# A change to a kernel

A Trainium2 kernel in Tile. Each change is traced through the code before it is run; then its result is given, and at the end why.

## The inputs

From the reference program:

~~~python
D_MODEL = 1024
BATCH = 1
SEQ = 1024
DEPTH = 1
DEC_BATCH = 1
DEC_SEQ = 32
PAST_LEN = 256
CHUNK = 64
GLA_H = 6
GLA_DK = 32
GLA_DV = 64
GLA_RANK = 16
GLA_GATE_NORM = 16.0
HG_H = 5
HG_DK = 64
HG_DV = 64
ML_H = 5
ML_DK = 64
ML_DV = 64
ML_CONV = 4
D_MIX = GLA_H * GLA_DV + HG_H * HG_DV + ML_H * ML_DV
D_FF = 2816
FFN_CONV = 3
EPS = 1e-6
NEG_BIG = -1e30
SPLIT_SIZES = (GLA_H * GLA_DK, GLA_H * GLA_DK, GLA_H * GLA_DV, GLA_RANK, GLA_H * GLA_DV,
               HG_H * HG_DK, HG_H * HG_DK, HG_H * HG_DV, HG_H * HG_DV,
               ML_H * ML_DK, ML_H * ML_DK, ML_H * ML_DV, ML_H, ML_H, ML_H * ML_DV)
N_IN = sum(SPLIT_SIZES)
kernel_name = 'hybrid_gla_hgrn2_mlstm_stream_step'
_drawn_inputs = setup_inputs
def setup_inputs(seed: int = 0) -> dict:
    key = jax.random.key(seed)
    ks = jax.random.split(key, 32)
    def nrm(k, shape, s):
        return s * jax.random.normal(k, shape, jnp.float32)
    def gain(k, shape):
        return 1.0 + 0.05 * jax.random.normal(k, shape, jnp.float32)
    D = D_MODEL
    return {
        'x_prompt': nrm(ks[0], (BATCH, SEQ, D), 1.0),
        'x_sample': nrm(ks[1], (DEC_BATCH, DEC_SEQ, D), 1.0),
        'state_gla': nrm(ks[2], (DEPTH, DEC_BATCH, GLA_H, GLA_DK, GLA_DV), 0.5),
        'state_hgrn': nrm(ks[3], (DEPTH, DEC_BATCH, HG_H, HG_DK, HG_DV), 1.0),
        'state_mlstm_C': nrm(ks[4], (DEPTH, DEC_BATCH, ML_H, ML_DK, ML_DV), 0.1),
        'state_mlstm_n': nrm(ks[5], (DEPTH, DEC_BATCH, ML_H, ML_DK), 0.1),
        'state_mlstm_m': nrm(ks[6], (DEPTH, DEC_BATCH, ML_H), 1.0),
        'cache_mlstm_conv': nrm(ks[7], (DEPTH, DEC_BATCH, ML_CONV - 1, 2 * ML_H * ML_DK), 1.0),
        'cache_ffn_conv': nrm(ks[8], (DEPTH, DEC_BATCH, FFN_CONV - 1, 2 * D_FF), 1.0),
        'g_mix_pre': gain(ks[9], (DEPTH, D)),
        'g_mix_post': gain(ks[10], (DEPTH, D)),
        'g_ffn_pre': gain(ks[11], (DEPTH, D)),
        'g_ffn_post': gain(ks[12], (DEPTH, D)),
        'w_in': nrm(ks[13], (DEPTH, D, N_IN), D ** -0.5),
        'gla_w_gate': nrm(ks[14], (DEPTH, GLA_RANK, GLA_H * GLA_DK), GLA_RANK ** -0.5),
        'gla_b_gate': nrm(ks[15], (DEPTH, GLA_H * GLA_DK), 0.1),
        'hgrn_lb': nrm(ks[16], (DEPTH, HG_H * HG_DK), 0.1),
        'ml_conv_w': nrm(ks[17], (DEPTH, ML_CONV, 2 * ML_H * ML_DK), ML_CONV ** -0.5),
        'ml_conv_b': nrm(ks[18], (DEPTH, 2 * ML_H * ML_DK), 0.01),
        'ml_b_i': nrm(ks[19], (DEPTH, ML_H), 0.1),
        'ml_b_f': jnp.linspace(3.0, 6.0, ML_H, dtype=jnp.float32)[None, :] + nrm(ks[20], (DEPTH, ML_H), 0.1),
        'g_head': gain(ks[21], (DEPTH, D_MIX)),
        'w_out': nrm(ks[22], (DEPTH, D_MIX, D), D_MIX ** -0.5),
        'ffn_w_up': nrm(ks[23], (DEPTH, D, 2 * D_FF), D ** -0.5),
        'ffn_conv_w': nrm(ks[24], (DEPTH, FFN_CONV, 2 * D_FF), FFN_CONV ** -0.5),
        'ffn_conv_b': nrm(ks[25], (DEPTH, 2 * D_FF), 0.01),
        'ffn_w_down': nrm(ks[26], (DEPTH, D_FF, D), D_FF ** -0.5),
    }
def setup_inputs(seed=0):
    import zlib
    import numpy as np
    out = dict(_drawn_inputs(seed))
    spreads = {}
    factors = {'ml_conv_b': 2.765, 'ffn_conv_b': 6.807}
    for name, (base, spread) in spreads.items():
        noise = np.random.default_rng([zlib.crc32(name.encode()), seed]).standard_normal(out[name].shape)
        drawn = base * np.exp(spread * noise) if base else spread * noise
        out[name] = __import__('jax').numpy.asarray(drawn.astype(out[name].dtype))
    for name, factor in factors.items():
        out[name] = (out[name] * factor).astype(out[name].dtype)
    return out
~~~

## The kernel

This version passes the check below. Parts that the changes do not touch are left out, as marked.

~~~python
from contextlib import ExitStack
import numpy as np
import concourse.bass as bass
import concourse.tile as tile
from concourse import mybir
from concourse._compat import with_exitstack
F32 = mybir.dt.float32
F32R = mybir.dt.float32r
BF16 = mybir.dt.bfloat16
I32 = mybir.dt.int32
AF = mybir.ActivationFunctionType
ALU = mybir.AluOpType
PSUM = bass.MemoryType.PSUM
DRAM = bass.MemoryType.DRAM
D = 1024
SEQ = 1024
DEC = 32
NTOK = SEQ + DEC
DFF = 2816
NF = DFF // 128
EPS = 1e-6
GROUPS = [(0, 384, 0), (384, 384, 0), (768, 256, 32)]
FGROUPS = [(0, 512, 32), (512, 512, 0)]
LEVELS = [32, 16, 8, 4, 2, 1]
HEADS = []
# ... lines 26 to 29 left out
SPREAD = [
# ... lines 31 to 37 left out
PLANE = [0, 1, 2, 3, 8, 10, 4, 6, 5, 7, 9]
TILES = [(0, 4), (4, 6), (6, 8), (8, 11)]
SPREADQ = [
# ... lines 41 to 47 left out
HCOL = [64 * (0, 2, 1, 3, 4)[i] for i in range(5)]
TC = dict(schedule_with_timeline_sim=True)
IN_NAMES = ["xp", "xs", "w_feat", "w_tok", "w_out", "w_up", "w_dn", "vecs", "gcols", "grows", "wg",
            "mconv", "mcache", "fconv", "fcache", "s_gh", "s_c", "s_m", "rowb", "masks", "cf"]
OUTS = [
# ... lines 53 to 57 left out
def body(ctx: ExitStack, tc: tile.TileContext, a: dict):
    nc = tc.nc
    act, dve, pool, pe, sp = nc.scalar, nc.vector, nc.gpsimd, nc.tensor, nc.sync
    def bc(ap, n):
        return ap.broadcast_to([*ap.shape[:-1], n]) if ap.shape[-1] == 1 else ap
    def mm3(ps, lh, rh, first, last):
        pe.matmul(ps, lh[0], rh[0], start=first, stop=False)
        pe.matmul(ps, lh[0], rh[1], start=False, stop=False)
        pe.matmul(ps, lh[1], rh[0], start=False, stop=last)
    def split(hi, lo, src, eng=None, heng=None):
        if heng is None:
            act.copy(hi, src)
        else:
            heng.tensor_copy(hi, src)
        (eng or pool).tensor_tensor(lo, src, hi.bitcast(F32), op=ALU.subtract)
    def tanh(out, in_, scale):
        act.activation(out, in_, AF.Tanh, scale=scale)
    dr = ctx.enter_context(tc.tile_pool(name="dr", bufs=1, space=DRAM))
    cp = ctx.enter_context(tc.tile_pool(name="cp", bufs=1))
    psb = ctx.enter_context(tc.tile_pool(name="psb", bufs=3, space=PSUM))
    mxs = ExitStack()
    mx = mxs.enter_context(tc.tile_pool(name="mx", bufs=1, side="left"))
    psm = mxs.enter_context(tc.tile_pool(name="psm", bufs=2, space=PSUM))
    pfs = ExitStack()
    pf = pfs.enter_context(tc.tile_pool(name="pf", bufs=1, side="left"))
    p1s = ExitStack()
    p1 = p1s.enter_context(tc.tile_pool(name="p1", bufs=1, side="right"))
    qkb_d = dr.tile([8, 128, 3, 4, 128], F32, name="qkb_d")
    qkbs_d = dr.tile([128, 3, 4, DEC], F32, name="qkbs_d")
    mqk_d = dr.tile([8, 128, 6, 128], F32, name="mqk_d")
    mqks_d = dr.tile([128, 6, DEC], F32, name="mqks_d")
    a_d = dr.tile([8, 2, 320], F32, name="a_d")
    as_d = dr.tile([1, 160], F32, name="as_d")
    v_d = dr.tile([NTOK, 1024], F32, name="v_d")
    g_d = dr.tile([NTOK, 1024], F32, name="g_d")
    cat_d = dr.tile([NTOK, 1024], F32, name="cat_d")
    x2_d = dr.tile([NTOK, 1024], F32, name="x2_d")
    def xsrc(t0, n):
        return a["xp"][t0:t0 + n, :] if t0 < SEQ else a["xs"][t0 - SEQ:t0 - SEQ + n, :]
    x_in = {}
    def load_x(u):
        n = 128 if u < 8 else DEC
        x = p1.tile([128, 1024], F32, tag="x", name=f"x{u}", bufs=3)
        sp.dma_start(x[:n], xsrc(128 * u, n))
        return x
    x_in[0] = load_x(0)
    def const(name, shape, dt=F32, src=None):
        t = cp.tile(shape, dt, name=name)
        if src is not None:
            sp.dma_start(t, src)
        return t
# ... lines 109 to 111 left out
    for _h in range(2):
        wraw[0, _h] = p1.tile([128, 4, 256], F32, tag="wr", name=f"wt0_0_{_h}r", bufs=3)
# ... lines 114 to 123 left out
    rowb = const("rowb_sb", [128, 2], F32, a["rowb"])
    ident = const("ident", [128, 128])
    pool.memset(ident, 0.0)
    pool.affine_select(out=ident, in_=ident, compare_op=ALU.not_equal, fill=1.0, base=0,
                       pattern=[[-1, 128]], channel_multiplier=1)
    mhalf = const("mhalf", [128, 16])
    pool.memset(mhalf, -0.5)
    pool.memset(halo, 0.0)
    mlast = const("mlast", [128, 1])
    dve.memset(mlast, 0.0)
# ... lines 134 to 147 left out
    oml = const("oml", [128, 4])
    dve.tensor_scalar(oml, lb, -1.0, 1.0, op0=ALU.mult, op1=ALU.add)
    def rstd_of(out, ss, n, cols, width):
        pool.tensor_scalar(out, ss, 1.0 / width, EPS, op0=ALU.mult, op1=ALU.add)
        pool.tensor_tensor(out, out, mhalf[:n, :cols], op=ALU.pow)
    Ld = [mx.tile([128, 4, 128], F32, name=f"Ld{i}") for i in range(2)]
    Qz = [mx.tile([128, 11, 64], F32, name=f"Qz{i}") for i in range(2)]
    qz = mx.tile([128, 11, 128], F32, name="qz")
    kt2 = mx.tile([128, 2, 512], F32, name="kt2")
    mqz = mx.tile([128, 5, 128], F32, name="mqz")
    kw2 = mx.tile([128, 2, 5, 64], F32, name="kw2")
    vm = [mx.tile([128, 5, 65], F32, name=f"vm{i}") for i in range(1)]
    def mixer_zeros():
        for t in (*Ld, *Qz, qz):
            dve.memset(t, 0.0)
        for t in (kt2, mqz, kw2, P):
            pool.memset(t, 0.0)
        for t in vm:
            pool.memset(t, 1.0)
    mi = psm.tile([128, 2, 256], F32, name="mi", bufs=1)
    turn = [0]
    def small(*shape):
        turn[0] ^= 1
        w = int(np.prod(shape))
        t = mi[:, turn[0], :w]
        return t if len(shape) == 1 else t.rearrange("p (a b) -> p a b", b=shape[1])
    gh = mx.tile([128, 1024], F32, name="gh")
    sp.dma_start(gh, a["grows"][2:3, :].broadcast_to([128, 1024]))
    cols_of, dcs_of = {}, {}
    HSET = (2, 0, 4, 5)
    VGD = (lambda b, h: b > 0, lambda b, h: True, lambda b, h: True)
    pws, wo, KA = ExitStack(), [], 3
    wo_pool = []
    def out_weights(pool_, ks):
        h, l = (pool_.tile([128, len(ks), 1024], F32R, name=f"wo{t}{ks[0]}") for t in "hl")
        for i, k in enumerate(ks):
            r = wo_pool[0].tile([128, 1024], F32, tag="wor", name=f"wor{k}", bufs=3)
            sp.dma_start(r, a["w_out"][k])
            split(h[:, i], l[:, i], r, dve if k % 2 else pool)
            wo.append((h[:, i], l[:, i]))
    def units_of(g):
        t0, pl, sl = GROUPS[g]
        us = [(t0 // 128 + i, 128 * i, 128) for i in range(pl // 128)]
        if sl:
            us.append((8, pl, sl))
        return us
    def norm_tiles(g):
        T = GROUPS[g][1] + GROUPS[g][2]
        return (p1.tile([128, 8, T], F32R, tag="xh", name=f"xh{g}"),
                p1.tile([128, 8, T], F32R, tag="xl", name=f"xl{g}"))
    xn_of = {}
    def scale_x(g):
        for (u, off, n) in units_of(g):
            x = x_in.pop(u, None)
            x = load_x(u) if x is None else x
            if g == 0:
                jk = mx.tile([128, 1024], BF16, tag=("gt", "cat", "qkb")[u], name=f"jk{u}", bufs=1)
            else:
                jk = p1.tile([128, 1024], BF16, tag="jk", name=f"jk{u}", bufs=1)
            ss = p1.tile([128, 1], F32, tag="ss", name=f"ss{u}", bufs=2)
            act.activation(jk[:n], x[:n], AF.Square, accum_out=ss[:n])
            rs = p1.tile([128, 1], F32, tag="rs", name=f"rs{u}", bufs=2)
            rstd_of(rs[:n], ss[:n], n, 1, 1024)
            dve.tensor_scalar(x[:n], x[:n], rs[:n], None, op0=ALU.mult)
            xn_of[u] = x
            yield
    def norm_group(g, xh, xl):
        for (u, off, n) in units_of(g):
            x = xn_of[u]
            for hf in range(2):
                ps = psb.tile([128, 4, 128], F32, tag="big", name=f"xt{u}{hf}")
                for k in range(4):
                    c = 512 * hf + 128 * k
                    pe.transpose(ps[:, k, :n], x[:n, c:c + 128], ident[:n, :n])
                xg = p1.tile([128, 4, 128], F32, tag="xg", name=f"xg{u}{hf}", bufs=2)
                dve.tensor_tensor(xg[:, :, :n], ps[:, :, :n],
                                  gcols[:, 4 * hf:4 * hf + 4].unsqueeze(2).broadcast_to([128, 4, n]), op=ALU.mult)
                split(xh[:, 4 * hf:4 * hf + 4, off:off + n], xl[:, 4 * hf:4 * hf + 4, off:off + n], xg[:, :, :n],
                      dve if g == 0 or not hf else pool)
            yield
    def weights(src, pool_, name, shape, tags=("wr", "wh", "wl"), bufs=(3, 4), eng=None, raw=None, heng=None):
        r = raw
        if r is None:
            r = pool_.tile(shape, F32, tag=tags[0], name=f"{name}r", bufs=bufs[0])
            sp.dma_start(r, src)
        h = pool_.tile(shape, F32R, tag=tags[1], name=f"{name}h", bufs=bufs[1])
        l = pool_.tile(shape, F32R, tag=tags[2], name=f"{name}l", bufs=bufs[1])
        split(h, l, r, eng, heng)
        return h, l, r
    def out_units(g, dst, dst_s, rng, src, smp_off=None, rows=slice(0, 128)):
        t0, pl, sl = GROUPS[g]
        u0, nu = t0 // 128, pl // 128
        sp.dma_start(dst[(slice(u0, u0 + nu), rows) + rng].rearrange("u p n -> p u n"),
                     src[rows, :pl].rearrange("p (u n) -> p u n", n=128))
        if sl:
            so = pl if smp_off is None else smp_off
            sp.dma_start(dst_s[(rows,) + rng], src[rows, so:so + sl])
    def inproj(g, xh, xl, normed, scaled=None):
        t0, pl, sl = GROUPS[g]
        T = pl + sl
        R = slice(96, 101)
        def t1(tag, bufs=1, w=T, dt=F32):
            return pf.tile([128, w], dt, tag=tag, name=f"{tag}_{g}", bufs=bufs)
        def feat(t):
            wh, wl, _ = weights(a["w_feat"][t], p1, f"wf{g}_{t}", [128, 8, 128],
                             eng=dve if g == 0 and t in (6,) else None, heng=dve if t in HSET else None, raw=wraw.pop(t, None))
            ps = psb.tile([128, 512], F32, tag="big", name=f"pf{g}_{t}")
            for k in range(8):
                mm3(ps[:, :T], (wh[:, k, :], wl[:, k, :]), (xh[:, k, :], xl[:, k, :]), k == 0, k == 7)
            return ps
        def conv(j, ps):
            rows = 128 if j < 4 else 64
            W = 3 + pl + (3 + sl if sl else 0)
# ... lines 261 to 269 left out
            L = W - 3
# ... lines 271 to 281 left out
        def vg(blk):
            ws = [weights(a["w_tok"][blk, hf], p1, f"wt{g}_{blk}_{hf}", [128, 4, 256], raw=wraw.pop((blk, hf), None), eng=dve if VGD[g](blk, hf) else pool) for hf in range(2)]
            for (u, off, n) in units_of(g):
                ps = psb.tile([128, 512], F32, tag="big", name=f"pv{u}_{blk}")
                for k in range(8):
                    wh, wl, _ = ws[k // 4]
                    mm3(ps[:n, :256], (xh[:, k, off:off + n], xl[:, k, off:off + n]),
                        (wh[:, k % 4, :], wl[:, k % 4, :]), k == 0, k == 7)
                o = mx.tile([128, 256], F32, tag="vg", name=f"vg{u}_{blk}", bufs=3)
                t = t0 + off
                if blk < 4:
                    act.copy(o[:n], ps[:n, :256])
                    sp.dma_start(v_d[t:t + n, 256 * blk:256 * blk + 256], o[:n])
                    yield
                    continue
                c0 = 256 * (blk - 4)
                th = mx.tile([128, 256], F32, tag="vth", name=f"vth{u}_{blk}", bufs=1)
                tanh(th[:n], ps[:n, :256], 0.5)
                ns = min(max(704 - c0, 0), 256)
                if ns:
                    dve.scalar_tensor_tensor(th[:n, :ns], th[:n, :ns], 1.0, ps[:n, :ns], op0=ALU.add, op1=ALU.mult)
                if ns < 256:
                    dve.tensor_scalar(th[:n, ns:], th[:n, ns:], 1.0, None, op0=ALU.add)
                pool.tensor_tensor(o[:n], th[:n], gh[:n, c0:c0 + 256], op=ALU.mult)
                sp.dma_start(g_d[t:t + n, c0:c0 + 256], o[:n])
                yield
        early = vg(0)
        for _ in normed:
# ... lines 310 to 324 left out
        fr4, e8 = (pf.tile([128, m, T], F32, tag=t, name=f"{t}_{g}", bufs=1) for (t, m) in (("fr", 4), ("e", 8)))
        e4, fx4, er = e8[:, 0:4], e8[:, 4:7], e8[:, 7]
        pool.memset(er, 0.0)
        def decay(f, fill):
            fr, e = fr4[:, f], e4[:, f]
            fill(fr)
            dve.scalar_tensor_tensor(e, fr, -1.0, fr, op0=ALU.mult, op1=ALU.min)
            act.activation(e, e, AF.Exp)
            if f:
                dve.tensor_scalar(fx4[:, f - 1], fr, -44.0, None, op0=ALU.max)
                act.activation(fx4[:, f - 1], fx4[:, f - 1], AF.Exp, scale=-1.0)
                dve.tensor_scalar(fx4[:, f - 1], fx4[:, f - 1], lb[:, f:f + 1], None, op0=ALU.mult)
        def logs():
            with tc.high_priority(offset=LNA):
                act.activation(e8, e8, AF.Ln, bias=1.0)
# ... lines 340 to 354 left out
        def store_q(f, q):
            out_units(g, qkb_d, qkbs_d, (0, f, slice(None)), q)
        def store_k(f, k, rows=slice(0, 128)):
            out_units(g, qkb_d, qkbs_d, (1, f, slice(None)), k, None, rows)
        def silu_q(q, ps, r0):
            th = t1("th", 1, T + 3)[:, :T]
            tanh(th[r0:], ps[r0:, :T], 0.5)
            dve.tensor_scalar(th[r0:], th[r0:], 0.0625, 0.0625, op0=ALU.mult, op1=ALU.add)
            dve.tensor_tensor(q[r0:], th[r0:], ps[r0:, :T], op=ALU.mult)
        z0 = psb.tile([128, 512], F32, tag="big", name=f"z0_{g}")
        pe.matmul(z0[:, :T], wg[64:80, 0:128], gg[64:80, :], start=True, stop=True)
        decay(0, lambda fr: act.activation(fr, z0[:, :T], AF.Identity, bias=vecs[:, 0:1]))
        def rows():
# ... lines 368 to 390 left out
            for (o, mo, n, c) in segs:
# ... lines 392 to 405 left out
                ci += nch
            u0, nu = t0 // 128, pl // 128
            sp.dma_start(a_d[u0:u0 + nu].rearrange("u c (h n) -> h (u c) n", n=64),
                         bb[R, :pl].rearrange("p (k c) -> p k c", c=64))
# ... lines 410 to 412 left out
            for f in range(3):
                pe.matmul(dcp[:, f, :ci], self_[R, 128 * f:128 * f + 128], dc[R, :ci], start=True, stop=True)
            dcs = mx.tile([128, 3, 8], F32, tag="dcs", name=f"dcs{g}", bufs=2)
            act.copy(dcs[:, :, :ci], dcp[:, :, :ci])
            dcs_of[g] = dcs
            for (u, off, n) in units_of(g):
                pt = small(128)
                pe.transpose(pt[:n, :], st[:, off:off + n], ident)
                cl = mx.tile([128, 128], F32, tag="cols", name=f"cols{u}", bufs=6)
                act.copy(cl[:n], pt[:n])
                cols_of[u] = cl
        dve.scalar_tensor_tensor(er[R], fm[R], -1.0, fm[R], op0=ALU.mult, op1=ALU.min)
        act.activation(er[R], er[R], AF.Exp)
# ... lines 426 to 428 left out
        for t, f in ((6, 1), (7, 2)):
            ps = feat(t)
            decay(f, lambda fr, ps=ps: act.copy(fr, ps[:, :T]))
            yield
        ps3 = feat(3)
        z3 = psb.tile([128, 512], F32, tag="big", name=f"z3_{g}")
        pe.matmul(z3[:64, :T], wg[64:80, 128:192], gg[64:80, :], start=True, stop=True)
        def fill3(fr):
            act.activation(fr[:64], z3[:64, :T], AF.Identity, bias=vecs[:64, 3:4])
            act.copy(fr[64:], ps3[64:, :T])
# ... lines 439 to 465 left out
        silu_q(q, ps1, 64)
        store_q(3, q)
        yield
        for t, j in ((10, 0), (11, 1), (12, 2), (13, 3)):
            conv(j, feat(t))
            yield
        if g == 2:
            pfs.close()
            pw = pws.enter_context(tc.tile_pool(name="pw", bufs=1, side="left"))
            wo_pool.append(pw)
            out_weights(pw, range(KA))
        for blk in range(1, 8):
            yield from vg(blk)
            if blk == 5 and g < 2:
                for _ in scale_x(g + 1):
                    pass
    state = {}
    def spread(eng, dst, fn, n, half=None):
        for (r0, nr, fs, psl) in SPREAD:
            fn(slice(r0, r0 + nr), fs, psl)
    AHEAD = 100
    LNA = 100
    def first(fn, *args, **kw):
        with tc.high_priority(offset=AHEAD):
            fn(*args, **kw)
    def mixer(u, g, ci0):
        n = 128 if u < 8 else DEC
        t0 = 128 * u
        chunks = [(0, 64), (64, 64)] if u < 8 else [(0, DEC)]
        cl = chunks[0][1]
        nch = len(chunks)
        levels = [c for c in LEVELS if 2 * c <= cl]
        qkb = mx.tile([128, 1536], F32, tag="qkb", name=f"qkb{u}", bufs=1)
        sp.dma_start(qkb[:, :12 * n], (qkb_d[u] if u < 8 else qkbs_d).rearrange("p a f n -> p (a f n)"))
        q4, k4, b4 = (qkb[:, 4 * n * i:4 * n * (i + 1)].rearrange("p (f n) -> p f n", n=n) for i in range(3))
        mqk = mx.tile([128, 768], F32, tag="mqk", name=f"mqk{u}", bufs=1)
# ... lines 502 to 506 left out
        v = mx.tile([128, 704], F32, tag="v", name=f"v{u}", bufs=1)
        sp.dma_start(v[:n], v_d[t0:t0 + n, :704])
        vmt = vm[0]
        sp.dma_start(vmt[:n, :, :64], v_d[t0:t0 + n, 704:].rearrange("t (h d) -> t h d", d=64))
        gt = mx.tile([128, 1024], F32, tag="gt", name=f"gt{u}", bufs=1)
        sp.dma_start(gt[:n], g_d[t0:t0 + n, :])
        ab = mx.tile([128, 320], F32, tag="ab", name=f"ab{u}", bufs=2)
        if u < 8:
            for c in range(2):
                sp.dma_start(ab[64 * c:64 * c + 64, :], a_d[u, c:c + 1].broadcast_to([64, 320]))
        else:
            sp.dma_start(ab[:n, :160], as_d.broadcast_to([n, 160]))
        ab3 = ab[:, :5 * cl].rearrange("p (h n) -> p h n", n=cl)
        cols = cols_of[u]
        dcs = dcs_of[g]
        if u in (0, 8):
            S = mx.tile([128, 4, 64], F32, tag="S", name=f"S{u}", bufs=3)
            C = mx.tile([128, 3, 65], F32, tag="C", name=f"C{u}", bufs=3)
# ... lines 525 to 527 left out
            else:
                sp.dma_start(S, a["s_gh"])
                sp.dma_start(C, a["s_c"])
            state["S", u == 8], state["C", u == 8] = S, C
        yield
        eb = mx.tile([128, 512], F32, tag="x", name=f"eb{u}", bufs=NX)
# ... lines 534 to 536 left out
        dec = mx.tile([128, 4, 2], F32, tag="dec", name=f"dec{u}", bufs=2)
        ec = ebf.rearrange("p (f k c) -> p f k c", f=4, c=cl)
        dve.tensor_copy(dec[:, :, :nch].unsqueeze(3), ec[:, :, :, cl - 1:cl])
        spread(dve, qz, lambda r, fs, psl: dve.tensor_tensor(qz[r, psl, :n], q4[r, fs, :], eb4[r, fs, :], op=ALU.mult), n)
        kh = mx.tile([128, 512], F32, tag="x", name=f"kh{u}", bufs=NX)
        khf = kh[:, :4 * n]
        b5 = b4.rearrange("p f (k c) -> p (f k) c", c=cl)
        dve.tensor_tensor(khf.rearrange("p (m c) -> p m c", c=cl), b5[:, :, cl - 1:cl].broadcast_to([128, 4 * nch, cl]),
                          b5, op=ALU.subtract)
        act.activation(khf, khf, AF.Exp)
        dve.tensor_tensor(khf, khf, k4.rearrange("p f n -> p (f n)"), op=ALU.mult)
        for f0 in (0, 2):
            kps = small(2, 128)
            for f in (f0, f0 + 1):
                first(pe.transpose, kps[:n, f - f0, :], khf[:, f * n:f * n + n], ident)
            for ch, (o, m) in enumerate(chunks):
                act.copy(kt2[o:o + m, ch, 128 * f0:128 * f0 + 256], kps[o:o + m].rearrange("p f n -> p (f n)"))
        yield
        bf = b4.rearrange("p f n -> p (f n)")
        def second(t, c):
            return t.rearrange("p h (b two c) -> p h b two c", two=2, c=c)[:, :, :, 1, :]
        def put(c, src):
            mk = masks[:n, lev_index[c]:lev_index[c] + 1, :cl]
            dst = P[:n, :, :cl]
            if c:
                mk, dst, src = second(mk, c), second(dst, c), src.rearrange("p h (b c) -> p h b c", c=c)
            dve.copy_predicated(dst, mk.broadcast_to([n, 11, *mk.shape[2:]]), src)
        li = 0
        for c in levels:
            x = mx.tile([128, 512], F32, tag="x", name=f"x{u}_{c}", bufs=NX)
# ... lines 567 to 572 left out
            Q = Qz[li % 2]
            if c > 1:
                L = Ld[li % 2][:, :, :n]
# ... lines 576 to 580 left out
            else:
                L = k4
# ... lines 583 to 589 left out
            sc = psm.tile([128, 11, 32], F32, tag="sc", name=f"sc{u}_{c}", bufs=2)
# ... lines 591 to 600 left out
            if c == 2:
                z = mx.tile([128, 512], F32, tag="x", name=f"x{u}_0", bufs=NX)
# ... lines 603 to 608 left out
        og = psm.tile([128, 6, 64], F32, tag="o", name=f"og{u}", bufs=2)
        oh = psm.tile([128, 5, 64], F32, tag="o", name=f"oh{u}", bufs=2)
        Ss = []
        for ch, (o, m) in enumerate(chunks):
            S = state["S", u == 8]
# ... lines 614 to 618 left out
            Sn = mx.tile([128, 4, 64], F32, tag="S", name=f"S{u}_{ch}", bufs=3)
# ... lines 620 to 633 left out
        cat = mx.tile([128, 1024], F32, tag="cat", name=f"cat{u}", bufs=1)
        ss = mx.tile([128, 16], F32, tag="hss", name=f"hss{u}", bufs=2)
        rs = mx.tile([128, 16], F32, tag="hrs", name=f"hrs{u}", bufs=2)
        def finish(o3, c0, h0, nh, ho):
            sq = mx.tile([128, 384], F32, tag="sq", name=f"sq{u}_{h0}", bufs=1)
            sq3 = sq[:n, :64 * nh].rearrange("p (h d) -> p h d", d=64)
            act.activation(sq3, o3, AF.Square)
            dve.tensor_reduce(ss[:n, h0:h0 + nh], sq3, axis=mybir.AxisListType.X, op=ALU.add)
            rstd_of(rs[:n, h0:h0 + nh], ss[:n, h0:h0 + nh], n, nh, 64)
            for (i0, step, cnt, cc) in ho:
                sl_ = slice(i0, i0 + step * (cnt - 1) + 1, step)
                dst = cat[:n, cc:cc + 64 * cnt].rearrange("p (h d) -> p h d", d=64)
                dve.tensor_tensor(dst, o3[:, sl_, :],
                                  rs[:n, h0:h0 + nh][:, sl_].unsqueeze(2).broadcast_to([n, cnt, 64]), op=ALU.mult)
            pool.tensor_tensor(cat[:n, c0:c0 + 64 * nh], cat[:n, c0:c0 + 64 * nh], gt[:n, c0:c0 + 64 * nh], op=ALU.mult)
        finish(og[:n], 0, 0, 6, [(0, 1, 6, 0)])
        finish(oh[:n], 384, 6, 5, [(0, 2, 2, 384), (1, 2, 2, 512), (4, 1, 1, 640)] if False else
# ... lines 651 to 655 left out
        sm = psm.tile([128, 5, 64], F32, tag="sc", name=f"sm{u}", bufs=2)
        for f in range(3):
            rows, hs = (128, slice(2 * f, 2 * f + 2)) if f < 2 else (64, slice(4, 5))
            for (o, m) in chunks:
                first(pe.matmul, sm[o:o + m, hs, :m], mk[:rows, f, o:o + m], mqz[:rows, hs, o:o + m], start=True, stop=True)
        w = mx.tile([128, 320], F32, tag="w", name=f"w{u}", bufs=1)
        w3 = w[:n, :5 * cl].rearrange("p (h n) -> p h n", n=cl)
        dve.tensor_tensor(w3, ab3[:n], cols[:n, 0:5].unsqueeze(2).broadcast_to([n, 5, cl]), op=ALU.add)
        dve.tensor_tensor(w3, w3, caus[:n, :cl].unsqueeze(1).broadcast_to([n, 5, cl]), op=ALU.min)
        act.activation(w3, w3, AF.Exp)
        dve.tensor_tensor(w3, w3, sm[:n, :, :cl], op=ALU.mult)
        yield
        for (h0, h1) in ((0, 4), (4, 5)):
            kp = small(4, 64)
            if h0 == 0:
                for f in range(2):
                    first(pe.transpose, kp[:n, 2 * f:2 * f + 2, :].rearrange("p h d -> p (h d)"), mk[:, f, :], ident)
            else:
                first(pe.transpose, kp[:n, 0, :], mk[:64, 2, :], ident[:64, :64])
            for ch, (o, m) in enumerate(chunks):
                dve.tensor_tensor(kw2[o:o + m, ch, h0:h1], kp[o:o + m, :h1 - h0],
                                  cols[o:o + m, 96 + h0:96 + h1].unsqueeze(2).broadcast_to([m, h1 - h0, 64]), op=ALU.mult)
        Cs = []
        for ch, (o, m) in enumerate(chunks):
            C = state["C", u == 8]
            Cs.append(C)
            um = small(3, 65)
            for h in range(5):
                r0 = 64 * (h % 2)
                first(pe.matmul, um[r0:r0 + 64, h // 2, :], kw2[:n, ch, h, :], vmt[:n, h, :], start=True, stop=True)
            Cn = mx.tile([128, 3, 65], F32, tag="C", name=f"C{u}_{ch}", bufs=3)
            ci = ci0 + ch
            dve.tensor_tensor(Cn, C, dcs[:, :, ci:ci + 1].broadcast_to([128, 3, 65]), op=ALU.mult)
            dve.tensor_tensor(Cn[:, 0:2], Cn[:, 0:2], um[:, 0:2], op=ALU.add)
            dve.tensor_tensor(Cn[:64, 2], Cn[:64, 2], um[:64, 2], op=ALU.add)
            state["C", u == 8] = Cn
        yield
        om = psm.tile([128, 5, 65], F32, tag="o", name=f"om{u}", bufs=2)
        oi = psm.tile([128, 5, 65], F32, tag="o", name=f"oi{u}", bufs=2)
        for h in range(5):
            for ch, (o, m) in enumerate(chunks):
                first(pe.matmul, oi[o:o + m, h, :], mqz[:, h, o:o + m], Cs[ch][:, h // 2, :], start=True, stop=True)
                first(pe.matmul, om[o:o + m, h, :], w[o:o + m, h * cl:h * cl + m], vmt[o:o + m, h, :], start=True, stop=True)
        yield
        hn = mx.tile([128, 5, 65], F32, tag="hn", name=f"hn{u}", bufs=1)
        dve.tensor_tensor(hn[:n], oi[:n], cols[:n, 32:37].unsqueeze(2).broadcast_to([n, 5, 65]), op=ALU.mult)
        dve.tensor_tensor(hn[:n], hn[:n], om[:n], op=ALU.add)
        den = mx.tile([128, 8], F32, tag="den", name=f"den{u}", bufs=2)
        hd = hn[:n, :, 64:65]
        dve.scalar_tensor_tensor(den[:n, :5].unsqueeze(2), hd, -1.0, hd, op0=ALU.mult, op1=ALU.max)
        dve.tensor_tensor(den[:n, :5], den[:n, :5], cols[:n, 64:69], op=ALU.max)
        dve.reciprocal(den[:n, :5], den[:n, :5])
        dve.tensor_tensor(hn[:n, :, :64], hn[:n, :, :64], den[:n, :5].unsqueeze(2).broadcast_to([n, 5, 64]), op=ALU.mult)
        finish(hn[:n, :, :64], 704, 11, 5, [(0, 1, 5, 704)])
        if u in (7, 8):
            sp.dma_start(a["p_c" if u == 7 else "q_c"], state["C", u == 8])
        sp.dma_start(cat_d[t0:t0 + n, :], cat[:n])
        yield
    NX = 3
    P = mx.tile([128, 11, 64], F32, name="P")
    lev_index = {16: 0, 8: 1, 4: 2, 2: 3, 1: 4, 0: 5}
    def outproj_setup(p2):
        out_weights(p2, range(KA, 8))
        gm = p2.tile([128, 1024], F32, name="gm")
        sp.dma_start(gm, a["grows"][0:1, :].broadcast_to([128, 1024]))
        xga = p2.tile([128, 8, FGROUPS[0][1] + 2 + FGROUPS[0][2]], F32, name="xga")
        pool.memset(xga[:, :, FGROUPS[0][1]:FGROUPS[0][1] + 2], 0.0)
        return gm, xga
    def outproj(p2, W, u):
        gm, xga = W
        n = 128 if u < 8 else DEC
        t0 = 128 * u
        ct = p2.tile([128, 1024], F32, tag="ct", name=f"ct{u}", bufs=1)
        sp.dma_start(ct[:n], cat_d[t0:t0 + n, :])
        x = p2.tile([128, 1024], F32, tag="xr", name=f"xr{u}", bufs=1)
        sp.dma_start(x[:n], xsrc(t0, n))
        ch = p2.tile([128, 8, 128], F32R, tag="ch", name=f"ch{u}", bufs=1)
        cl = p2.tile([128, 8, 128], F32R, tag="cl", name=f"cl{u}", bufs=1)
        for hf in range(2):
            ps = psb.tile([128, 4, 128], F32, tag="big", name=f"ctp{u}{hf}")
            for k in range(4):
                c = 512 * hf + 128 * k
                pe.transpose(ps[:, k, :n], ct[:n, c:c + 128], ident[:n, :n])
            s = slice(4 * hf, 4 * hf + 4)
            act.copy(ch[:, s, :n], ps[:, :, :n])
            dve.tensor_tensor(cl[:, s, :n], ps[:, :, :n], ch[:, s, :n].bitcast(F32), op=ALU.subtract)
        yield
        ss = p2.tile([128, 6], F32, tag="oss", name=f"oss{u}", bufs=2)
        z = p2.tile([128, 1024], F32, tag="z", name=f"z{u}", bufs=2)
        for hf in range(2):
            ps = psb.tile([128, 512], F32, tag="big", name=f"zp{u}{hf}")
            c = slice(512 * hf, 512 * hf + 512)
            for k in range(8):
                mm3(ps[:n], (ch[:, k, :n], cl[:, k, :n]), (wo[k][0][:, c], wo[k][1][:, c]), k == 0, k == 7)
            act.activation(z[:n, c], ps[:n], AF.Square, accum_out=ss[:n, hf:hf + 1])
            act.copy(z[:n, c], ps[:n])
            yield
        pool.tensor_tensor(ss[:n, 2:3], ss[:n, 0:1], ss[:n, 1:2], op=ALU.add)
        rstd_of(ss[:n, 3:4], ss[:n, 2:3], n, 1, 1024)
        dve.scalar_tensor_tensor(z[:n], z[:n], ss[:n, 3:4], gm[:n], op0=ALU.mult, op1=ALU.mult)
        dve.tensor_tensor(x[:n], z[:n], x[:n], op=ALU.add)
        sp.dma_start(x2_d[t0:t0 + n, :], x[:n])
        off = [o for (t, o, m) in ffn_units(0) if t == t0]
        if not off:
            return
        off = off[0]
        act.activation(z[:n], x[:n], AF.Square, accum_out=ss[:n, 4:5])
        rstd_of(ss[:n, 5:6], ss[:n, 4:5], n, 1, 1024)
        dve.tensor_scalar(z[:n], x[:n], ss[:n, 5:6], None, op0=ALU.mult)
        for hf in range(2):
            ps = psb.tile([128, 4, 128], F32, tag="big", name=f"fxt{u}{hf}")
            for k in range(4):
                c = 512 * hf + 128 * k
                pe.transpose(ps[:, k, :n], z[:n, c:c + 128], ident[:n, :n])
            dve.tensor_tensor(xga[:, 4 * hf:4 * hf + 4, off:off + n], ps[:, :, :n],
                              gcols[:, 8 + 4 * hf:12 + 4 * hf].unsqueeze(2).broadcast_to([128, 4, n]), op=ALU.mult)
        yield
    def ffn_units(g):
        t0, pl, sl = FGROUPS[g]
        us = [(t0 + 128 * i, 128 * i, 128) for i in range(pl // 128)]
        if sl:
            us.append((SEQ, pl + 2, sl))
        return us
    fx_of = {}
    def ffn_tiles(p4, g):
        t0, pl, sl = FGROUPS[g]
        T = pl + (2 + sl if sl else 0)
        fx_of[g] = (p4.tile([128, 8, T], F32R, tag="fxh", name=f"fxh{g}", bufs=1),
                    p4.tile([128, 8, T], F32R, tag="fxl", name=f"fxl{g}", bufs=1))
        return fx_of[g]
    def ffn_norm(p4, g, xs_):
        t0, pl, sl = FGROUPS[g]
        xh, xl = xs_
        for (t, off, n) in ffn_units(g):
            x = p4.tile([128, 1024], F32, tag="fx", name=f"fx{t}", bufs=2)
            sp.dma_start(x[:n], x2_d[t:t + n, :])
            jk = p4.tile([128, 1024], BF16, tag="fjk", name=f"fjk{t}")
            ss = p4.tile([128, 2], F32, tag="fss", name=f"fss{t}", bufs=2)
# ... lines 794 to 796 left out
            for hf in range(2):
                ps = psb.tile([128, 4, 128], F32, tag="big", name=f"fxt{t}{hf}")
                for k in range(4):
                    c = 512 * hf + 128 * k
                    pe.transpose(ps[:, k, :n], x[:n, c:c + 128], ident[:n, :n])
                xg = p4.tile([128, 4, 128], F32, tag="fxg", name=f"fxg{t}{hf}", bufs=2)
                dve.tensor_tensor(xg[:, :, :n], ps[:, :, :n],
                                  gcols[:, 8 + 4 * hf:12 + 4 * hf].unsqueeze(2).broadcast_to([128, 4, n]), op=ALU.mult)
                split(xh[:, 4 * hf:4 * hf + 4, off:off + n], xl[:, 4 * hf:4 * hf + 4, off:off + n], xg[:, :, :n],
                      dve)
            yield
    GF = 2
    WUE = lambda j: dve
    WDE = lambda j: None
    def ffn(p4, p5, psf, gp, g):
        xh, xl = fx_of[g]
        t0, pl, sl = FGROUPS[g]
        T = pl + (2 + sl if sl else 0)
        parts = [(0, T)] if T <= 512 else [(0, 274), (274, T - 274)]
        us = ffn_units(g)
        acc = p5.tile([128, 8, T] if sl else [128, len(us), 1024], F32, tag="acc", name=f"acc{g}", bufs=1)
        def up(j):
            wh, wl, _ = weights(a["w_up"][j], p4, f"wu{g}_{j}", [128, 8, 128], ("wur", "wuh", "wul"), (2, 3), eng=WUE(j))
            uu = p4.tile([128, 2 + T], F32, tag="uu", name=f"uu{g}_{j}", bufs=2)
            y = p4.tile([128, T], F32, tag="uy", name=f"uy{g}_{j}", bufs=3)
            for (o, n) in parts:
                ps = psb.tile([128, 512], F32, tag="big", name=f"pu{g}_{j}_{o}")
# ... lines 824 to 836 left out
        def residual(i, t, n):
            x = p5.tile([128, 1024], F32, tag="xres", name=f"fr{t}", bufs=5)
            sp.dma_start(x[:n], x2_d[t:t + n, :])
            xres[i] = x
        def finish(i, t, n, src, eng):
            x = xres.pop(i)
            ss = p4.tile([128, 4], F32, tag="fss", name=f"gss{t}", bufs=2)
            jk = p4.tile([128, 1024], BF16, tag="fjk", name=f"gjk{t}")
            if len(src) == 1:
                act.activation(jk[:n], src[0], AF.Square, accum_out=ss[:n, 0:1])
            else:
                for hf in range(2):
                    act.activation(jk[:n, 512 * hf:512 * hf + 512], src[hf], AF.Square, accum_out=ss[:n, 2 + hf:3 + hf])
                pool.tensor_tensor(ss[:n, 0:1], ss[:n, 2:3], ss[:n, 3:4], op=ALU.add)
            rstd_of(ss[:n, 1:2], ss[:n, 0:1], n, 1, 1024)
            for hf in range(2):
                c = slice(512 * hf, 512 * hf + 512)
                z = src[hf] if len(src) == 2 else src[0][:, c]
                y = p5.tile([128, 512], F32, tag="yt", name=f"yt{t}{hf}", bufs=2)
                dve.scalar_tensor_tensor(y[:n], z, ss[:n, 1:2], gp[:n, c], op0=ALU.mult, op1=ALU.mult)
                eng.tensor_tensor(x[:n, c], x[:n, c], y[:n], op=ALU.add)
                sp.dma_start(a["yp"][t:t + n, c] if t < SEQ else a["ys"][:, c], x[:n, c])
        def accumulate(dst, ps, first):
            if first:
                act.copy(dst, ps)
            else:
                dve.tensor_tensor(dst, dst, ps, op=ALU.add)
        def down(f0, hs, wd):
# ... lines 865 to 868 left out
            if sl:
                for (o, m) in parts:
                    for d in range(8):
                        c = slice(128 * d, 128 * d + 128)
                        ps = psf.tile([128, 512], F32, tag="dn", name=f"pd{g}_{f0}_{o}_{d}", bufs=4)
# ... lines 874 to 877 left out
                for (i, (t, off, n)) in enumerate(us if end else []):
                    src = []
                    for hf in range(2):
                        ps = psf.tile([128, 512], F32, tag="dn", name=f"pt{g}_{i}{hf}", bufs=4)
# ... lines 882 to 884 left out
                    finish(i, t, n, src, pool)
                return
            for i, (t, off, n) in enumerate(us):
                for hf in range(2):
                    c = slice(512 * hf, 512 * hf + 512)
                    ps = psf.tile([128, 512], F32, tag="dn", name=f"pd{g}_{f0}_{i}{hf}", bufs=4)
                    for e in range(GF):
                        mm3(ps[:n], (hs[e][0][:, off:off + n], hs[e][1][:, off:off + n]),
                            (wd[e][0][:, c], wd[e][1][:, c]), e == 0, e == GF - 1)
                    accumulate(acc[:n, i, c], ps[:n], f0 == 0)
                if end:
                    finish(i, t, n, [acc[:n, i]], pool if i < 1 else dve)
        before = None
        for f0 in range(0, NF, GF):
            hs, wd = [], []
            for f in range(f0, f0 + GF):
# ... lines 901 to 904 left out
                hh = p5.tile([128, T], F32R, tag="hh", name=f"hh{g}_{f}", bufs=2 * GF)
                hl = p5.tile([128, T], F32R, tag="hl", name=f"hl{g}_{f}", bufs=2 * GF)
                act.copy(hh, yg)
                dve.tensor_tensor(hl, yg, hh.bitcast(F32), op=ALU.subtract)
                hs.append((hh, hl))
                wd.append(weights(a["w_dn"][f], p5, f"wd{g}_{f}", [128, 1024], ("wdr", "wdh", "wdl"), (2, 2 * GF), eng=WDE(f)))
            if f0 + GF == NF and g == 0:
                for _ in ffn_norm(p4, 1, ffn_tiles(p4, 1)):
                    pass
# ... lines 914 to 916 left out
        down(*before)
    def chain_of(*gens):
        for x in gens:
            yield from x
    side = []
    def pump(k):
        while k > 0 and side:
            try:
                next(side[0])
                k -= 1
            except StopIteration:
                side.pop(0)
    def merge(main, nmain, nside):
        done = 0
        for i, _ in enumerate(main):
            want = (i + 1) * nside // nmain
            pump(want - done)
            done = want
    def mixers(g):
        us = [(u, 2 * i) for i, (u, off, n) in enumerate(units_of(g))]
        return chain_of(*[mixer(u, g, c) for (u, c) in us[-1:] + us[:-1]]) if us[-1][0] == 8 else \
            chain_of(*[mixer(u, g, c) for (u, c) in us])
    NMIX, NIN = 17, 12 + 2 + 24
    for g in range(3):
        xs_ = norm_tiles(g)
        n_side = (0, 3 * NMIX - 6, 3 * NMIX)[g]
        scaled = scale_x(0) if g == 0 else None
        if scaled:
            next(scaled)
            next(scaled)
        merge(inproj(g, *xs_, norm_group(g, *xs_), scaled), NIN, n_side)
        if g == 0:
            mixer_zeros()
        side.append(mixers(g))
    p1s.close()
    p2s = ExitStack()
    p2 = p2s.enter_context(tc.tile_pool(name="p2", bufs=1, side="right"))
    W = outproj_setup(p2)
    merge(chain_of(*[outproj(p2, W, u) for u in (0, 1, 2, 3, 4, 5, 8)]), 26, 3 * NMIX + 6)
    pump(1000)
    pws.close()
    mxs.close()
    p4s = ExitStack()
    p4 = p4s.enter_context(tc.tile_pool(name="p4a", bufs=1, side="left"))
    psf = p4s.enter_context(tc.tile_pool(name="psf", bufs=4, space=PSUM))
    fhalo = p4.tile([128, 44, 2], F32, name="fhalo")
    pool.memset(fhalo, 0.0)
    fconv = p4.tile([128, 44, 4], F32, name="fconv_sb")
    sp.dma_start(fconv, a["fconv"])
    fcache = p4.tile([128, 44, 2], F32, name="fcache_sb")
    sp.dma_start(fcache, a["fcache"])
    xh, xl = ffn_tiles(p4, 0)
    for k in range(0, 8, 2):
        split(xh[:, k:k + 2], xl[:, k:k + 2], W[1][:, k:k + 2], dve)
    for _ in chain_of(*[outproj(p2, W, u) for u in (6, 7)]):
        pass
    p2s.close()
    p5 = p4s.enter_context(tc.tile_pool(name="p4b", bufs=1, side="right"))
    gp = p5.tile([128, 1024], F32, name="gp")
    sp.dma_start(gp, a["grows"][1:2, :].broadcast_to([128, 1024]))
    ffn(p4, p5, psf, gp, 0)
    ffn(p4, p5, psf, gp, 1)
    sp.dma_start(a["p_fc"], fhalo)
    sp.dma_start(a["q_fc"], fcache)
    p4s.close()
def _layout(i):
# ... lines 983 to 985 left out
    at = np.concatenate([[0], np.cumsum(sizes)])
    gq, gk, gv, gg, gr, hq, hf, hi, hg, mq, mk, mv, mi, mf, mo = (w_in[:, at[j]:at[j + 1]] for j in range(15))
# ... lines 988 to 995 left out
    w_tok = np.ascontiguousarray(wt.transpose(3, 0, 2, 1, 4))
    w_out = np.asarray(i["w_out"])[0].reshape(8, 128, 1024)
    w_up = np.ascontiguousarray(np.asarray(i["ffn_w_up"])[0].reshape(8, 128, 44, 128).transpose(2, 1, 0, 3))
    w_dn = np.asarray(i["ffn_w_down"])[0].reshape(NF, 128, 1024)
# ... lines 1000 to 1012 left out
    def qk_tiles(v):
        v = np.asarray(v)
        o = np.zeros((128, 6) + v.shape[:-1], f)
        vt = np.moveaxis(v, -1, 0)
        o[:, 0], o[:, 1], o[:64, 4] = vt[:128], vt[128:256], vt[256:320]
        o[:, 2], o[:, 3], o[:64, 5] = vt[320:448], vt[448:576], vt[576:640]
        return o
    mconv = np.concatenate([qk_tiles(np.asarray(i["ml_conv_w"])[0]), qk_tiles(np.asarray(i["ml_conv_b"])[0])[:, :, None]], 2)
    mcache = qk_tiles(np.asarray(i["cache_mlstm_conv"])[0, 0])
    def ff_tiles(v):
        v = np.asarray(v)
        return np.moveaxis(v.reshape(v.shape[:-1] + (44, 128)), (-1, -2), (0, 1))
    fconv = np.concatenate([ff_tiles(np.asarray(i["ffn_conv_w"])[0]), ff_tiles(np.asarray(i["ffn_conv_b"])[0])[:, :, None]], 2)
    fcache = ff_tiles(np.asarray(i["cache_ffn_conv"])[0, 0])
# ... lines 1027 to 1041 left out
    def lev(c):
        return (p // (2 * c) == col // (2 * c)) & (p % (2 * c) < c) & (col % (2 * c) >= c)
# ... lines 1044 to 1049 left out
    for h, (_, r0, dk, _) in enumerate(HEADS):
# ... lines 1051 to 1056 left out
    def gh(s):
        g = np.concatenate([s[:, 0].reshape(4, 32, 64), s[:64, 3].reshape(2, 32, 64)])
        h = np.concatenate([s[:, 1].reshape(2, 64, 64), s[:, 2].reshape(2, 64, 64), s[64:, 3][None]])
        return g[None, None], h[None, None]
    def cn(s):
        t = np.concatenate([s[:, 0].reshape(2, 64, 65), s[:, 1].reshape(2, 64, 65), s[:64, 2][None]])
        return np.ascontiguousarray(t[:, :, :64])[None, None], np.ascontiguousarray(t[:, :, 64])[None, None]
    def mc(s):
        v = np.concatenate([s[:, 0], s[:, 1], s[:64, 4], s[:, 2], s[:, 3], s[:64, 5]])
        return np.ascontiguousarray(v.T)[None, None]
    def fc(s):
        return np.ascontiguousarray(s.transpose(2, 1, 0).reshape(2, 2 * DFF))[None, None]
# ... lines 1069 to 1074 left out
def kernel(**inputs):
# ... lines 1076 to 1080 left out
    for name in IN_NAMES:
        arr = lay[name]
        arrays[f"in_{name}"] = arr
        args[name] = nc.dram_tensor(f"in_{name}", arr.shape, mybir.dt.from_np(arr.dtype), kind="ExternalInput").ap()
    for name, shape in OUTS:
        args[name] = nc.dram_tensor(f"out_{name}", shape, F32, kind="ExternalOutput").ap()
# ... lines 1087 to 1091 left out
~~~

## The check

Each version is built for the chip and then run in the instruction-level simulator with its race detector on. The run must end, and the outputs must be finite and agree with the reference within bounds. A version can fail by a data race, a semaphore race, a deadlock, NaN or inf, wrong values, a read of memory that it has not written, or a refusal by the build. The simulator fills memory that was never written with NaN and refuses most reads of bytes that still belong to an earlier tile. Tile gives a tile its slot at its first write; tiles of one tag take their slots in the order in which the code first writes them, while other ready work may be reordered; a deadlock over slots is found when the kernel is built.

## Change 1, to the kernel above

~~~diff
--- before.py
+++ after.py
@@ -176,15 +176,14 @@
     cols_of, dcs_of = {}, {}
     HSET = (2, 0, 4, 5)
     VGD = (lambda b, h: b > 0, lambda b, h: True, lambda b, h: True)
-    pws, wo, KA = ExitStack(), [], 3
-    wo_pool = []
-    def out_weights(pool_, ks):
-        h, l = (pool_.tile([128, len(ks), 1024], F32R, name=f"wo{t}{ks[0]}") for t in "hl")
-        for i, k in enumerate(ks):
-            r = wo_pool[0].tile([128, 1024], F32, tag="wor", name=f"wor{k}", bufs=3)
-            sp.dma_start(r, a["w_out"][k])
-            split(h[:, i], l[:, i], r, dve if k % 2 else pool)
-            wo.append((h[:, i], l[:, i]))
+    pws, wo_raw, ring = ExitStack(), [], []
+    NRING, CT0 = 7, 6
+    ct_of = {}
+    def load_cat(u):
+        n = 128 if u < 8 else DEC
+        ct = ring[0](f"ct{u}")
+        sp.dma_start(ct[:n], cat_d[128 * u:128 * u + n, :])
+        ct_of[u] = ct
     def units_of(g):
         t0, pl, sl = GROUPS[g]
         us = [(t0 // 128 + i, 128 * i, 128) for i in range(pl // 128)]
@@ -472,14 +471,18 @@
         if g == 2:
             pfs.close()
             pw = pws.enter_context(tc.tile_pool(name="pw", bufs=1, side="left"))
-            wo_pool.append(pw)
-            out_weights(pw, range(KA))
+            ring.append(lambda name: pw.tile([128, 1024], F32, tag="ring", name=name, bufs=NRING))
+            for k in range(8):
+                if k == CT0:
+                    load_cat(0)
+                wo_raw.append(ring[0](f"wor{k}"))
+                sp.dma_start(wo_raw[k], a["w_out"][k])
         for blk in range(1, 8):
             yield from vg(blk)
             if blk == 5 and g < 2:
                 for _ in scale_x(g + 1):
                     pass
-    state = {}
+    state, mixed = {}, set()
     def spread(eng, dst, fn, n, half=None):
         for (r0, nr, fs, psl) in SPREAD:
             fn(slice(r0, r0 + nr), fs, psl)
@@ -709,44 +712,59 @@
         finish(hn[:n, :, :64], 704, 11, 5, [(0, 1, 5, 704)])
         if u in (7, 8):
             sp.dma_start(a["p_c" if u == 7 else "q_c"], state["C", u == 8])
-        sp.dma_start(cat_d[t0:t0 + n, :], cat[:n])
+        if u == 7:
+            ct_of[u] = cat
+        else:
+            sp.dma_start(cat_d[t0:t0 + n, :], cat[:n])
+        mixed.add(u)
         yield
     NX = 3
     P = mx.tile([128, 11, 64], F32, name="P")
     lev_index = {16: 0, 8: 1, 4: 2, 2: 3, 1: 4, 0: 5}
     def outproj_setup(p2):
-        out_weights(p2, range(KA, 8))
+        woh = p2.tile([128, 8, 1024], F32R, name="woh")
+        wol = p2.tile([128, 8, 1024], F32R, name="wol")
+        for k in range(8):
+            split(woh[:, k, :], wol[:, k, :], wo_raw[k], dve if k % 2 else pool)
         gm = p2.tile([128, 1024], F32, name="gm")
         sp.dma_start(gm, a["grows"][0:1, :].broadcast_to([128, 1024]))
-        xga = p2.tile([128, 8, FGROUPS[0][1] + 2 + FGROUPS[0][2]], F32, name="xga")
+        xga = p2.tile([128, 8, FGROUPS[0][1] + 2 + FGROUPS[0][2]], F32, tag="xga", name="xga", bufs=1)
         pool.memset(xga[:, :, FGROUPS[0][1]:FGROUPS[0][1] + 2], 0.0)
-        return gm, xga
-    def outproj(p2, W, u):
-        gm, xga = W
-        n = 128 if u < 8 else DEC
-        t0 = 128 * u
-        ct = p2.tile([128, 1024], F32, tag="ct", name=f"ct{u}", bufs=1)
-        sp.dma_start(ct[:n], cat_d[t0:t0 + n, :])
-        x = p2.tile([128, 1024], F32, tag="xr", name=f"xr{u}", bufs=1)
-        sp.dma_start(x[:n], xsrc(t0, n))
-        ch = p2.tile([128, 8, 128], F32R, tag="ch", name=f"ch{u}", bufs=1)
-        cl = p2.tile([128, 8, 128], F32R, tag="cl", name=f"cl{u}", bufs=1)
+        return gm, woh, wol, xga
+    def to_halves(ch, cl, src, n, name):
         for hf in range(2):
-            ps = psb.tile([128, 4, 128], F32, tag="big", name=f"ctp{u}{hf}")
+            ps = psb.tile([128, 4, 128], F32, tag="big", name=f"{name}{hf}")
             for k in range(4):
                 c = 512 * hf + 128 * k
-                pe.transpose(ps[:, k, :n], ct[:n, c:c + 128], ident[:n, :n])
+                pe.transpose(ps[:, k, :n], src[:n, c:c + 128], ident[:n, :n])
             s = slice(4 * hf, 4 * hf + 4)
             act.copy(ch[:, s, :n], ps[:, :, :n])
             dve.tensor_tensor(cl[:, s, :n], ps[:, :, :n], ch[:, s, :n].bitcast(F32), op=ALU.subtract)
-        yield
+    def outproj(p2, W, u, tile_of):
+        gm, woh, wol, xga = W
+        n = 128 if u < 8 else DEC
+        t0 = 128 * u
+        while u not in mixed:
+            pump(1)
+        if u not in ct_of:
+            load_cat(u)
+        if u < 7 or u == 8:
+            x = tile_of(f"xr{u}")
+            sp.dma_start(x[:n], xsrc(t0, n))
+        ch = p2.tile([128, 8, 128], F32R, tag="ch", name=f"ch{u}", bufs=1)
+        cl = p2.tile([128, 8, 128], F32R, tag="cl", name=f"cl{u}", bufs=1)
+        to_halves(ch, cl, ct_of.pop(u), n, f"ctp{u}")
+        yield
+        if u == 7:
+            x = tile_of(f"xr{u}")
+            sp.dma_start(x[:n], xsrc(t0, n))
         ss = p2.tile([128, 6], F32, tag="oss", name=f"oss{u}", bufs=2)
-        z = p2.tile([128, 1024], F32, tag="z", name=f"z{u}", bufs=2)
+        z = tile_of(f"z{u}")
         for hf in range(2):
             ps = psb.tile([128, 512], F32, tag="big", name=f"zp{u}{hf}")
             c = slice(512 * hf, 512 * hf + 512)
             for k in range(8):
-                mm3(ps[:n], (ch[:, k, :n], cl[:, k, :n]), (wo[k][0][:, c], wo[k][1][:, c]), k == 0, k == 7)
+                mm3(ps[:n], (ch[:, k, :n], cl[:, k, :n]), (woh[:, k, c], wol[:, k, c]), k == 0, k == 7)
             act.activation(z[:n, c], ps[:n], AF.Square, accum_out=ss[:n, hf:hf + 1])
             act.copy(z[:n, c], ps[:n])
             yield
@@ -951,9 +969,10 @@
     p1s.close()
     p2s = ExitStack()
     p2 = p2s.enter_context(tc.tile_pool(name="p2", bufs=1, side="right"))
-    W = outproj_setup(p2)
-    merge(chain_of(*[outproj(p2, W, u) for u in (0, 1, 2, 3, 4, 5, 8)]), 26, 3 * NMIX + 6)
-    pump(1000)
+    wo = outproj_setup(p2)
+    merge(chain_of(*[outproj(p2, wo, u, ring[0]) for u in (0, 1, 2, 3, 8, 4, 5, 6)]), 29, 3 * NMIX + 2)
+    last = outproj(p2, wo, 7, lambda name: tail[name])
+    next(last)
     pws.close()
     mxs.close()
     p4s = ExitStack()
@@ -967,8 +986,10 @@
     sp.dma_start(fcache, a["fcache"])
     xh, xl = ffn_tiles(p4, 0)
     for k in range(0, 8, 2):
-        split(xh[:, k:k + 2], xl[:, k:k + 2], W[1][:, k:k + 2], dve)
-    for _ in chain_of(*[outproj(p2, W, u) for u in (6, 7)]):
+        split(xh[:, k:k + 2], xl[:, k:k + 2], wo[3][:, k:k + 2], dve)
+    tl = p2.tile([128, 2, 1024], F32, tag="xga", name="tail", bufs=1)
+    tail = {"xr7": tl[:, 0], "z7": tl[:, 1]}
+    for _ in last:
         pass
     p2s.close()
     p5 = p4s.enter_context(tc.tile_pool(name="p4b", bufs=1, side="right"))
~~~

### Trace

1. The diff, hunk by hunk.
 - Setup: `out_weights`, `wo_pool`, `KA` go. `wo_raw`, `ring`, `NRING, CT0 = 7, 6`, `ct_of`, `load_cat` come; `load_cat` reads `cat_d` into a ring tile.
 - `inproj`, g == 2: pool `pw` now holds only tag "ring", 7 slots of 4 KiB. It loads eight raw weight tiles, with ct0 before wor6.
 - `state, mixed`: adds a set.
 - `mixer`: for u == 7 `cat` stays in SBUF and its store goes; `mixed.add(u)` precedes the last yield.
 - `outproj_setup`: `woh`, `wol` in `p2`, eight splits; `xga` gets tag "xga", bufs=1.
 - `to_halves`/`outproj`: transposes factored out, pumping until `u` is mixed, x and z from `tile_of`; x for u = 7 comes after the first yield.
 - Driver: order 0,1,2,3,8,4,5,6, then one step of unit 7 before `pws` and `mxs` close.
 - Tail: `wo[3]` is split, then tile `tl` reuses the "xga" slot for xr7 and z7.

2. Ring slots by hand. wor0 to wor5 take six slots, ct0 the seventh. wor6 needs a release, for instance that of wor0, whose last readers are the two instructions of `split(woh[:, k, :], wol[:, k, :], wo_raw[k], ...)` at k = 0. wor7, xr0 and z0 can take the slots that other splits free. Splits 6 and 7 need wor6 and wor7, for which the slots that splits 0 and 1 free are enough. Within the ring there is no cycle.

3. Does the wor6 load close a larger cycle? It may wait for split 0, which writes `woh` in `p2`, on the right side where `p1` was. `p1` tiles must be released first. Among them are the "wr" tiles of `vg(1)` to `vg(7)` in g = 2, loaded by `sp.dma_start` later in the code than wor6. If sp were fixed in code order, wor6 would block those loads and hang. The order is not fixed: first writes within one tag are held to code order, but "wr" is a different tag from "ring", and those loads share no data with wor6. The scheduler can issue those ready loads while wor6 lacks a slot. The weights' matmuls finish, `p1` releases, split 0 runs and wor6 gets its slot. No ring tile is needed by `p1` work or by the mixers. The suspicion closes, though it remains the point that depends most on scheduling.

4. ct0's source: is `cat_d[0:128]` written before `load_cat(0)`? `side.append(mixers(g))` for g = 0 runs before g = 1, whose merge is planned for 3·17−6 = 45 side steps. Mixer 0 is budgeted 17 and comes first, so its `sp.dma_start(cat_d[t0:t0 + n, :], cat[:n])` is recorded well before the g = 2 load. `cat_d` is a Tile DRAM tile, so that read gets its wait.

5. Other units. `while u not in mixed: pump(1)` precedes `load_cat(u)`, and `mixed.add(u)` follows the store. Can the loop spin with `side` empty? Every unit is in one of the three chains and adds itself before its last yield, so each is reached. Chain g = 2 runs `us[-1:] + us[:-1]`, that is 8, 6, 7. Unit 8 in fifth place pumps through 3, 4, 5 and then 8; unit 4 is already mixed. Unit 8 loads 32 rows and every later use is cut to `n`. The mixers never call `outproj`, so no generator re-enters itself.

6. Merge counts. Units 0 to 3 and 8 yield 4 times (1 + 2 + 1), units 4, 5, 6 yield 3: 20 + 9 = 29, as written. Nine mixers budgeted at 17 steps make 153; 45 + 51 are planned earlier, leaving 57. The merge plans 53, and unit 7's loop pumps what is needed. With `pump(1000)` gone, is mixer code lost? Unit 7 is last, and after `mixed.add(7)` the mixer has only `yield`; the state stores come before it. Nothing is dropped.

7. `cat` of unit 7. Its "cat" slot has one buffer, but no later mixer takes it. The three `finish` calls write columns 0–383, 384–703 and 704–1023 of 128 rows, all that `to_halves` transposes. `next(last)` reaches the first yield after those transposes, ahead of `mxs.close()`, so a tile later placed there waits for them. `cat_d[896:1024]` is now unwritten; only `load_cat` reads `cat_d`, and `if u not in ct_of` skips it for 7. Closed.

8. ch7 and cl7 in `p2` hold the halves across the pool closings; `p2` stays open until `p2s.close()`, and no later tile takes those tags.

9. `tl` over `xga`. `xga` is [128, 8, 546] fp32, 17472 bytes; `tl` is 8192 bytes and fits. Writers of `xga` are the memset of columns 512:514 and the units of `ffn_units(0)`: t = 0, 128, 256, 384, 1024, so units 0–3 and 8, all traced in the merge. The readers are the four `split(... wo[3][:, k:k + 2], dve)`, and index 3 of `gm, woh, wol, xga` is `xga`. `tl` is first written by the xr7 load, which must await those reads. Does unit 7 touch `xga` later? `off` is empty for t0 = 896, so `return` comes first.

10. Name timing: `lambda name: tail[name]` is first called after the first yield, since for u = 7 the early `x` branch is skipped. By then `tail` is bound. "xr7" and "z7" match; `tl[:, 0]` and `tl[:, 1]` are [128, 1024] views with partitions in dim 0.

11. Live ring tiles in the merge: ct, x, z of one unit make three of seven; next units' tiles wait only on earlier readers. ct is released by transposes, x by the `x2_d` store, z by the add or the later transposes. Unit 6 finishes before `pws.close()`.

12. Space. Old `pw` was 24 + 12 = 36 KiB, new 28. Old `p2`, apart from the small oss, was 40 + 4 + 17472 B + 4 + 4 + 8 + 8 = 68 KiB + 17472 B; new is 64 + 4 + 17472 B + 8 = 76 KiB + 17472 B. The pair is 104 KiB + 17472 B both ways, so the peak beside `mx` does not grow. Beside `p4a` the growth is 8 KiB, with `mx` and `pw` gone; parts of `ffn` and `ffn_norm` are left out, so that total is not formed.

13. Operand legality. PSUM still goes through `psb` "big" with three banks, read by ScalarE and VectorE. Split subtractions on GpSimd touch SBUF only, which matters since the Trainium skill's PSUM page says GpSimd cannot access PSUM. `woh[:, k, c]` is [128, 512], and a 512-column fp32 output is exactly one 2 KiB bank, the limit that page gives. `woh` is written at every k before the matmuls that read it.

14. Weighing. No certain fault was met. The riskiest new access is the wor6 load, whose slot may wait on a split into a pool opened after `p1s.close()`; what closes it is that "wr" loads are another tag and may go ahead. The reuse of `xga` by `tl` closes on the `wo[3]` splits and the early `return`. The forecast is that the build finds an order and the outputs agree with the reference.

Verdict before the run: it passes the check (chance of passing: 84 in 100).

### Result

The version passed the check.

## Why change 1 passed

A near version deadlocked:

~~~text
DeadlockException: Deadlock detected!
Tile tail_8611 (needed by I-8612, InstDMACopy from kernel.py::751) is waiting for a slot of tag 'xga' of pool 'p2' (bufs=1); all of that tag's slots are held by xga_6909.
Tile ch6_8508 (needed by I-8515, InstTensorCopy from kernel.py::742) is waiting for a slot of tag 'ch' of pool 'p2' (bufs=1); all of that tag's slots are held by ch7_8455.
If the tiles on a line above must be live at the same time, raise bufs= for their tag or give some of them another tag.
  line 1106, in kernel: with tile.TileContext(nc, **TC) as tc:
~~~

From that version to this one (the hunks that bear on the fault; one other is left out):

~~~diff
--- before.py
+++ after.py
@@ -714,9 +714,8 @@
             sp.dma_start(a["p_c" if u == 7 else "q_c"], state["C", u == 8])
         if u == 7:
-            p2 = W[0]
-            ch_of[u] = [p2.tile([128, 8, 128], F32R, tag=t, name=f"{t}{u}", bufs=1) for t in ("ch", "cl")]
-            to_halves(*ch_of[u], cat, n, f"ctp{u}")
+            ct_of[u] = cat
         else:
             sp.dma_start(cat_d[t0:t0 + n, :], cat[:n])
+        mixed.add(u)
         yield
     NX = 3
@@ -746,15 +745,18 @@
         n = 128 if u < 8 else DEC
         t0 = 128 * u
-        if u not in ct_of and tile_of is ring[0]:
+        while u not in mixed:
+            pump(1)
+        if u not in ct_of:
             load_cat(u)
-        x = tile_of(f"xr{u}")
-        sp.dma_start(x[:n], xsrc(t0, n))
-        if u in ct_of:
-            ch = p2.tile([128, 8, 128], F32R, tag="ch", name=f"ch{u}", bufs=1)
-            cl = p2.tile([128, 8, 128], F32R, tag="cl", name=f"cl{u}", bufs=1)
-            to_halves(ch, cl, ct_of.pop(u), n, f"ctp{u}")
-            yield
-        else:
-            ch, cl = ch_of.pop(u)
+        if u < 7 or u == 8:
+            x = tile_of(f"xr{u}")
+            sp.dma_start(x[:n], xsrc(t0, n))
+        ch = p2.tile([128, 8, 128], F32R, tag="ch", name=f"ch{u}", bufs=1)
+        cl = p2.tile([128, 8, 128], F32R, tag="cl", name=f"cl{u}", bufs=1)
+        to_halves(ch, cl, ct_of.pop(u), n, f"ctp{u}")
+        yield
+        if u == 7:
+            x = tile_of(f"xr{u}")
+            sp.dma_start(x[:n], xsrc(t0, n))
         ss = p2.tile([128, 6], F32, tag="oss", name=f"oss{u}", bufs=2)
         z = tile_of(f"z{u}")
@@ -968,8 +970,8 @@
     p2s = ExitStack()
     p2 = p2s.enter_context(tc.tile_pool(name="p2", bufs=1, side="right"))
-    W.append(p2)
     wo = outproj_setup(p2)
     merge(chain_of(*[outproj(p2, wo, u, ring[0]) for u in (0, 1, 2, 3, 8, 4, 5, 6)]), 29, 3 * NMIX + 2)
-    pump(1000)
+    last = outproj(p2, wo, 7, lambda name: tail[name])
+    next(last)
     pws.close()
     mxs.close()
@@ -986,7 +988,7 @@
     for k in range(0, 8, 2):
         split(xh[:, k:k + 2], xl[:, k:k + 2], wo[3][:, k:k + 2], dve)
-    tail = p2.tile([128, 2, 1024], F32, tag="xga", name="tail", bufs=1)
-    parts = {"xr7": tail[:, 0], "z7": tail[:, 1]}
-    for _ in outproj(p2, wo, 7, parts.get):
+    tl = p2.tile([128, 2, 1024], F32, tag="xga", name="tail", bufs=1)
+    tail = {"xr7": tl[:, 0], "z7": tl[:, 1]}
+    for _ in last:
         pass
     p2s.close()
~~~

The place most easily broken is the one-slot tag "ch" (and "cl"). Code order decides which tile of a tag is written first, a rule stated with the check. In the near version mixer 7, pumped inside the merge, first wrote ch7 with `to_halves(*ch_of[u], cat, n, f"ctp{u}")`. The message shows ch7_8455 holding the slot that ch6_8508 needs.

Likely cycle: ch7 is freed only by unit 7's zp matmuls, whose "big" PSUM tiles follow unit 6's in code order. Unit 6's copies out of "big" need ch6. The tail line follows: xga_6909 is freed by the `wo[3]` splits, whose target pool opens after `pws.close()` and `mxs.close()`, so likely behind unit 6's ring tiles.

Here the mixer only records `ct_of[u] = cat`. The halves of 7 are made in `outproj`, started by `next(last)` after the merge, so ch6 is written and its readers traced before ch7. Moving xr7 below the first yield lets those transposes precede `pws.close()` while `tail` is still unbound.

On a chip. No chip run of this version is shown, and a pass in the simulator leaves that open.

The trace in hindsight. The forecast was right, but no step tested the order of ch6 and ch7, the place where the near version broke. Step 7 came nearest, placing `next(last)` ahead of `mxs.close()`; step 8 looked only at later tiles of those tags. Step 5 is false where unit 8 "pumps through 3, 4, 5 and then 8": unit 3's own `outproj` comes fourth and has already waited for 3, so at most 4, 5 and 8 remain. Step 11 is false where x is released "by the `x2_d` store" for units 0 to 3 and 8: after that store `act.activation(z[:n], x[:n], AF.Square, ...)` and `dve.tensor_scalar(z[:n], x[:n], ss[:n, 5:6], ...)` still read x. Steps 4 and 6 take 17 per mixer, which is the budget `NMIX`; the code yields 15 times per mixer, 14 for unit 8. Step 12 leaves the later total unformed. The pass settles the build doubts: step 3's wor6 wait, that space and the xga reuse.

To carry over. When a tile of a one-slot tag is first written inside an interleaved generator, list the code order of first writes for that tag, and check that each holder's last reader does not depend on a tile waiting behind it.
